# A change to a kernel

A Trainium2 kernel in raw Bass. Each change is traced through the code before it is run; then its result is given, and at the end why.

## The inputs

From the reference program:

~~~python
D_MODEL = 1024
BATCH = 1
SEQ = 512
DEPTH = 1
DEC_BATCH = 8
DEC_SEQ = 4
PAST_LEN = 4096
PAGE_SIZE = 128
MIX_WIDTH = D_MODEL
GROUP_W = MIX_WIDTH // 4
D_FF = 2816
NORM_EPS = 1e-6
A_CONV = 3
A_COLS = 3 * GROUP_W
B_CONV = 31
B_LN_EPS = 1e-5
B_COLS = 2 * GROUP_W
C_HEAD = 64
C_HEADS = GROUP_W // C_HEAD
C_DECAY_LORA = 32
C_A_LORA = 32
C_V_LORA = 16
C_G_LORA = 64
C_GN_EPS = 64e-5
C_COLS = 3 * GROUP_W + C_DECAY_LORA + C_A_LORA + C_G_LORA
POOL_WINDOWS = (2, 4, 8, 16)
POOL_GROUPS = len(POOL_WINDOWS)
POOL_GW = GROUP_W // POOL_GROUPS
POOL_BUF = max(POOL_WINDOWS) - 1
D_COLS = GROUP_W
IN_COLS = A_COLS + B_COLS + C_COLS + D_COLS
kernel_name = 'hymba_style_conv_rwkv7_pool_macaron_decoder_step'
~~~

The reference program's inputs, by name, type and shape:

~~~text
x_prompt: float32 [1, 512, 1024]
x_sample: float32 [8, 4, 1024]
state_conv_a: float32 [1, 8, 2, 256]
state_conv_b: float32 [1, 8, 30, 256]
state_shift_c: float32 [1, 8, 896]
state_wkv_c: float32 [1, 8, 4, 64, 64]
state_pool_d: float32 [1, 8, 15, 256]
ffn1_pre_g: float32 [1, 1024]
ffn1_post_g: float32 [1, 1024]
ffn1_w_gate: float32 [1, 1024, 2816]
ffn1_w_up: float32 [1, 1024, 2816]
ffn1_w_down: float32 [1, 2816, 1024]
mix_pre_g: float32 [1, 1024]
mix_post_g: float32 [1, 1024]
w_in: float32 [1, 1024, 2432]
w_out: float32 [1, 1024, 1024]
a_conv_w: float32 [1, 3, 256]
b_conv_w: float32 [1, 31, 256]
b_conv_b: float32 [1, 256]
b_ln_g: float32 [1, 256]
b_ln_b: float32 [1, 256]
c_mu: float32 [1, 896]
c_w0: float32 [1, 256]
c_w2: float32 [1, 32, 256]
c_a0: float32 [1, 256]
c_a2: float32 [1, 32, 256]
c_g2: float32 [1, 64, 256]
c_v0: float32 [0, 256]
c_v1: float32 [0, 256, 16]
c_v2: float32 [0, 16, 256]
c_k_k: float32 [1, 256]
c_k_a: float32 [1, 256]
c_r_k: float32 [1, 4, 64]
c_ln_g: float32 [1, 256]
c_ln_b: float32 [1, 256]
d_w: float32 [1, 4, 64, 64]
d_scale: float32 [1, 256]
ffn2_pre_g: float32 [1, 1024]
ffn2_post_g: float32 [1, 1024]
ffn2_w_gate: float32 [1, 1024, 2816]
ffn2_w_up: float32 [1, 1024, 2816]
ffn2_w_down: float32 [1, 2816, 1024]
~~~

## The kernel

This version passes the check below. Parts that the changes do not touch are left out, as marked.

~~~python
import numpy as np
from contextlib import ExitStack
import concourse.bass as bass
from concourse import mybir
F32 = mybir.dt.float32
F32R = mybir.dt.float32r
ALU = mybir.AluOpType
ACT = mybir.ActivationFunctionType
MUL, ADD, SUB = ALU.mult, ALU.add, ALU.subtract
P = 128
D = 1024
KD = D // P
NP_, NB, NT = 512, 8, 4
NS = NB * NT
N = NP_ + NS
H = N // 2
HP = NP_ - H
F = 2816
FT = F // P
# ... lines 20 to 28 left out
IN_TILES = (16, 12, 13, 10, 11, 14, 15, 17, 18, 6, 7, 8, 9, 4, 5, 0, 1, 2, 3)
NIN = len(IN_TILES)
# ... lines 31 to 46 left out
LORAW = 256
# ... lines 48 to 81 left out
def program(nc, a, o):
    with ExitStack() as ctx:
        sems = {}
        def S(name):
            if name not in sems:
                sems[name] = ctx.enter_context(nc.semaphore(name))
            return sems[name]
        def sb(name, shape, dt=F32):
            return ctx.enter_context(nc.sbuf_tensor(name, [P] + shape, dt))
        x = sb("x", [KD, N])
        XH = nc.sbuf_base + 31 & ~31
        xh, xl = sb("xh", [KD, N], F32R), sb("xl", [KD, N], F32R)
        RAW, SPL = 2, 4
        raw = sb("raw", [RAW, KD, P])
        WH = nc.sbuf_base + 31 & ~31
        wh, wl = sb("wh", [SPL, KD, P], F32R), sb("wl", [SPL, KD, P], F32R)
        con = sb("con", [NCON])
        par = sb("par", [NPAR])
        lora_w = sb("lora_w", [LORAW])
# ... lines 101 to 104 left out
        st2 = sb("st2", [4, 8])
# ... lines 106 to 133 left out
        kt = at("mix", "kt", [2, N])
# ... lines 135 to 146 left out
        lo, lo2 = lor[:, 0], lor[:, 1]
# ... lines 148 to 199 left out
        ps = ctx.enter_context(nc.psum_tensor("ps", [P, 8, 512], F32))
        def pair(n):
            return ps[:, 2 * n:2 * n + 2, 0:H]
# ... lines 203 to 206 left out
        ident, ones, hb = C_("ident"), C_("ones"), C_("hb")
        hsel = hb.rearrange("p (h c) -> p h c", h=2)[:, :, 0]
# ... lines 209 to 219 left out
        def split_hi(act, u0, i, s, k, skip=0, src=raw):
            loads = (u0 + s) // RAW + 1 - (SKIP % RAW == s % RAW and u0 + s > SKIP)
            act.wait_ge(S(f"w_full{s % RAW}"), i * 32 + 16 * loads)
            act.wait_ge(S("unit_done"), i * 4 + (u0 + s + 1))
# ... lines 224 to 229 left out
        def split_ready(pe, u0, i, s):
            pe.wait_ge(S("w_lo"), i * 4 + (u0 + s + 1 + RAW))
        def unit_done(eng, u0, i, s):
            eng.wait_ge(S("unit_done"), i * 4 + (u0 + s + 1 + SPL))
        def product(pe, out, s, order, right_h, right_l, before=None, opens=True, closes=True, parts=(0, 1)):
            for j in order:
                if before:
                    before(j)
                for left, right in ((wh, right_h), (wh, right_l), (wl, right_h)):
                    first, final = left is wh and right is right_h, left is wl
                    for n in parts:
                        last = pe.matmul(out[:, n], left[:, s, j], right[:, j, n * H:n * H + H], start=first and opens and j == order[0],
                                         stop=final and closes and j == order[-1])
            return last
        def tok(t):
            return slice(128 * t, 128 * t + 128) if t < 4 else slice(N - 128, N)
# ... lines 246 to 261 left out
        def root_act(act):
            act.wait_ge(S("n_first"), 1)
            act.activation(st[:, 1, 0:6], st2[:, 0, 0:6], ACT.Sqrt, scale=1.0 / D, bias=C_("eps", 1)).then_inc(S("n_root"), 1)
        def rb_act(act):
            act.wait_ge(S("n_spread"), 1)
            act.activation(halves(rb[:]), pair(3), ACT.Copy).then_inc(S("n_rb"), 1)
        def stats_dve(dve):
            dve.wait_ge(S("n_sum"), 1)
            dve.tensor_copy(st2[:, 0, 0:6], ps[:, 6, 0:6]).then_inc(S("n_first"), 1)
# ... lines 271 to 293 left out
        def half_root_act(act, n, h, second):
            if second:
                act.wait_ge(S("h_square"), 10 * (n // 2) + 5 * h + 5)
                act.activation(st2[:, 2, trio(h)], st2[:, 0, trio(h)], ACT.Sqrt, scale=1.0 / D, bias=C_("eps", 1)).then_inc(S("n_root"), 1)
# ... lines 298 to 305 left out
        def half_rec_dve(dve, n, h, second):
            root = st2[:, 2, trio(h)] if second else st[:, 1, trio(h)]
            dve.wait_ge(S("n_root"), mark(n, h, second) + 1)
            dve.reciprocal((st2[:, 3] if second else st[:, 2])[:, trio(h)], root).then_inc(S("n_rec"), 1)
        def square_dve(dve, n, h):
# ... lines 311 to 315 left out
            dve.scalar_tensor_tensor(u, ps[:, 2 + h, 3:6], c, r, MUL, MUL).then_inc(S("h_square"), 1)
            dve.wait_ge(S("h_square"), b + 1)
            dve.scalar_tensor_tensor(u, ps[:, 2 + h, 0:3], 2.0, u, MUL, ADD).then_inc(S("h_square"), 1)
# ... lines 319 to 381 left out
        def first_act(act):
            for k in range(KD):
                act.wait_ge(S(f"in_x{k}"), 16)
                act.activation(xh[:, k], x[:, k], ACT.Copy, scale=par_("g0", k)).then_inc(S("n_xh"), 1)
        def first_dve(dve, k):
            dve.wait_ge(S("n_xh"), k + 1)
            dve.scalar_tensor_tensor(xl[:, k], x[:, k], par_("g0", k), xh[:, k].bitcast(F32), MUL, SUB).then_inc(S("n_xl"), 1)
# ... lines 389 to 398 left out
        def high_act(act, n, h, k):
            c = part_of(h)
            act.wait_ge(S("h_x_new"), row(n, h, k) + 1 - KD)
            act.activation(xh[:, k, c], x[:, k, c], ACT.Copy, scale=par_(f"g{n + 1}", k)).then_inc(S("n_xh"), 1)
        def low_dve(dve, n, h, k):
            c = part_of(h)
            dve.wait_ge(S("n_xh"), row(n, h, k) + 1)
            dve.scalar_tensor_tensor(xl[:, k, c], x[:, k, c], par_(f"g{n + 1}", k), xh[:, k, c].bitcast(F32), MUL, SUB
# ... lines 407 to 415 left out
        def last_units_pe(pe, n, u0, first, order, right_h, right_l, free):
            for d in range(4, KD):
                split_ready(pe, u0, 0, first + d)
                free(d)
                product(pe, pair(d - 4), d - 4, order, right_h, right_l, parts=(0,)).then_inc(S("half_done"), 1)
            def second(d, lo, hi):
                return product(pe, pair(d - 4), d - 4, order[lo:hi], right_h, right_l, opens=lo == 0, closes=hi == KD, parts=(1,))
            if n == 5:
                second(4, 0, 5)
                half_sums_pe(pe, n, 0, 0)
                second(4, 5, KD).then_inc(S("unit_done"), 1)
                second(5, 0, 2)
                half_spread_pe(pe, n, 0, 0)
                second(5, 2, KD).then_inc(S("unit_done"), 1)
                second(6, 0, KD).then_inc(S("unit_done"), 1)
                second(7, 0, KD).then_inc(S("unit_done"), 1)
                return
            part = KD if n == 3 else 5
            second(4, 0, KD).then_inc(S("unit_done"), 1)
            last = second(5, 0, part)
            if part == KD:
                last.then_inc(S("unit_done"), 1)
            half_sums_pe(pe, n, 0, 0)
            if part < KD:
                second(5, part, KD).then_inc(S("unit_done"), 1)
# ... lines 441 to 443 left out
            second(6, 2, KD).then_inc(S("unit_done"), 1)
            second(7, 0, KD).then_inc(S("unit_done"), 1)
            half_spread_pe(pe, n, 0, 1)
        def ramp_pe(pe, n, u):
            def come(h, j):
                pe.wait_ge(S("n_xl"), row(n, h, j) + 1)
            pe.wait_ge(S("n_rb"), mark(n, 0, 0) + 1)
            for j in range(KD):
# ... lines 452 to 457 stand in the diff
                    half_sums_pe(pe, n, 1, 0)
                if j == 3:
                    half_sums_pe(pe, n, 1, 1)
                    half_spread_pe(pe, n, 1, 0)
                if j == 4:
                    pe.wait_ge(S("n_rb"), mark(n, 0, 1) + 1)
                    split_ready(pe, u, 0, 3)
                    product(pe, pair(3), 3, range(5), xh, xl, closes=False, parts=(0,))
                if j > 4:
                    product(pe, pair(3), 3, (j,), xh, xl, opens=False, closes=j == KD - 1, parts=(0,))
# ... lines 468 to 470 left out
            for j in range(KD - 2):
                come(1, j)
                for s in range(4):
                    product(pe, pair(s), s, (j,), xh, xl, opens=j == 0, closes=False, parts=(1,))
            for s in range(4):
                product(pe, pair(s), s, (KD - 2, KD - 1), xh, xl, None if s else lambda j: come(1, j), opens=False, parts=(1,)
                        ).then_inc(S("unit_done"), 1)
# ... lines 478 to 544 left out
        def final_dve(dve, leave_half):
# ... lines 546 to 550 left out
            def final_update(h, k):
                dve.wait_ge(S("n_spread"), mark(5, h) + 1)
                dve.scalar_tensor_tensor(tb3[:, k % 3, part_of(h)], f[:, k, part_of(h)], par_("g5", k), ps[:, 4 + h, 0:H], MUL, MUL
# ... lines 554 to 621 left out
        def fast_pool(pool, q, g):
            f0, nf = GROUPS[g]
            with pool.Fori(0, nf // 2) as i:
                for s in range(2):
                    n = 16 * q + f0 - FAST0 + s
                    gate, up = fast_raw(s, 0), fast_raw(s, 1)
# ... lines 628 to 631 left out
                    pool.tensor_tensor(sum_(1), sum_(0), gate[:, 0:4], SUB).then_inc(S("f_sum"), 1)
                    pool.wait_ge(S("f_lo"), i * 10 + (5 * n + 9))
                    pool.tensor_tensor(sum_(2), gate[:, 0:4], up[:, 0:4], SUB).then_inc(S("f_sum"), 1)
                    pool.wait_ge(S("f_sum"), i * 8 + (16 * q + 16 + 4 * n + 2))
                    pool.tensor_tensor(sum_(3), gate[:, 4:8], sum_(1), SUB).then_inc(S("f_sum"), 1)
        def fast_hi(act, q, g, i, s, k, u=None):
# ... lines 638 to 643 left out
            if u is not None:
                act.wait_ge(S("unit_done"), SPL + u - 4 + (1, 2, 2, 3, 4)[k])
            act.activation(left_to(wh, k), left_of(s, k), ACT.Copy).then_inc(S("f_hi"), 1)
        def fast_lo(dve, q, g, i, s, k):
            n = 16 * q + GROUPS[g][0] - FAST0 + s
            dve.wait_ge(S("f_hi"), i * 10 + (5 * n + k + 1))
            dve.tensor_tensor(left_to(wl, k), left_of(s, k), left_to(wh, k).bitcast(F32), SUB).then_inc(S("f_lo"), 1)
        def fast_pe(pe, q, g, i, s, dn):
            f0 = GROUPS[g][0]
            n = 16 * q + f0 - FAST0 + s
            pe.wait_ge(S("h_mul"), i * 2 + (FT * q + f0 + s + 1))
# ... lines 655 to 672 left out
        def fast_copy(act, q, g, i, s, k):
# ... lines 674 to 676 left out
            if k == 0:
                act.wait_ge(S("h_mul"), i * 2 + (FT * q + f0 + s + 1))
            if k == 3:
                act.wait_ge(S("h_lo"), i * 2 + (FT * q + f0 + s + 1))
# ... lines 681 to 687 left out
        def fast_gate(dve, q, g, i, s):
            n = 16 * q + GROUPS[g][0] - FAST0 + s
            dve.wait_ge(S("f_copy"), i * 8 + (4 * n + 4))
            dve.tensor_tensor(h32[:, s % 2, H:N], h32[:, s % 2, H:N], five[s % 2][:], ADD).then_inc(S("f_part"), 1)
            dve.wait_ge(S("f_done"), i * 14 + (7 * (n + 1) + 6))
            dve.tensor_tensor(silu[:, s % 2, H:N], fast_bank(s, 1), silu[:, s % 2, H:N], ADD).then_inc(S("gate"), 1)
        def fast_hidden(dve, q, g, i, s):
            f0 = GROUPS[g][0]
            n = 16 * q + f0 - FAST0 + s
            dve.wait_ge(S("silu"), i * 2 + (FT * q + f0 + s + 1))
# ... lines 698 to 700 left out
            dve.wait_ge(S("h_lo"), i * 2 + (FT * q + f0 + s + 1))
            dve.tensor_tensor(h32[:, s % 2, 0:H], silu[:, s % 2, 0:H], fast_bank(s, 0), MUL).then_inc(S("h_mul"), 1)
# ... lines 703 to 705 left out
        def fast_hidden_hi(act, q, g, i, s):
            act.wait_ge(S("h_mul"), i * 2 + (FT * q + GROUPS[g][0] + s + 1 + 2))
            act.activation(hidden_row(hh, i, s), h32[:, s % 2], ACT.Copy).then_inc(S("h_hi"), 1)
        def fast_hidden_lo(dve, q, g, i, s):
            dve.wait_ge(S("h_hi"), i * 2 + (FT * q + GROUPS[g][0] + s + 1))
            dve.tensor_tensor(hidden_row(hl, i, s), h32[:, s % 2], hidden_row(hh, i, s).bitcast(F32), SUB).then_inc(S("h_lo"), 1)
# ... lines 712 to 737 left out
        def slots_free(act, q, g, s):
            f0, nf = GROUPS[g]
            act.wait_ge(S("f_done"), 7 * (16 * q + f0 - FAST0 + nf) + (2, 4, 6, 7)[s])
            act.wait_ge(S("h_mul"), FT * q + f0 + nf - 1 + 1)
# ... lines 742 to 802 left out
        def rows_hi_act(act, q, k, u):
            act.wait_ge(S("q_row"), 8 * q + 4 + k + 1)
            act.wait_ge(S("unit_done"), SPL + u)
            act.activation(xh[:, k, 0:H], qb[:, 0, 0:H], ACT.Copy)
            act.activation(xh[:, 4 + k], qb[:, 1], ACT.Copy).then_inc(S("q_act"), 1)
        def rows_lo_dve(dve, q, k):
            dve.wait_ge(S("q_act"), 8 * q + 4 + k + 1)
            dve.tensor_tensor(xl[:, k, 0:H], qb[:, 0, 0:H], xh[:, k, 0:H].bitcast(F32), SUB)
            dve.tensor_tensor(xl[:, 4 + k], qb[:, 1], xh[:, 4 + k].bitcast(F32), SUB).then_inc(S("q_lo"), 1)
        def ffn_pool(pool, q, u0):
            done = S("f_sum")
            for k in range(4):
# ... lines 815 to 817 left out
                b11, b12, b21, b22 = qb[:, 0, 0:H], qb[:, 0, H:N], qb[:, 1, 0:H], qb[:, 1, H:N]
# ... lines 819 to 824 left out
            pool.wait_ge(S("unit_done"), SPL + u0 + 2 * GROUPS[0][1])
            for g in (1, 2):
                fast_pool(pool, q, g)
        def ffn_sp(sp, q, u0, begun=0):
            u = u0
            for g, (f0, nf) in enumerate(GROUPS):
                if g:
                    fast_sp(sp, q, g, u)
                    sp.wait_ge(S("f_lo"), 10 + 5 * (16 * q + f0 - FAST0 + nf - 1))
                    for s in range(2):
                        to = raw2[:, s, 0:nf, :].rearrange("p k n -> p (k n)")
                        sp.dma_start(to, a[f"w_d{q}_{g}"][s]).then_inc(S(f"w_full{s}"), 16)
                    sp.wait_ge(S("f_lo"), 10 + 5 * (16 * q + f0 - FAST0 + nf))
                    for s in range(2, KD):
                        load(sp, u, 0, s, a[f"w_d{q}_{g}"][s], nf)
# ... lines 840 to 845 left out
                with sp.Fori(0, 2) as i:
                    for s in range(4):
                        load(sp, u, i, s, a[f"w_d{q}_{g}"][bass.ds(i * 4 + s, 1)].rearrange("a p n -> p (a n)"), nf)
                u += KD
        def ffn_pe(pe, q, u0, n):
# ... lines 851 to 853 left out
            for s in range(0 if q else 4):
                split_ready(pe, u, 0, s)
                if s == 3:
                    pe.wait_ge(S("n_rb"), 1)
                if s == 2:
                    product(pe, pair(s), s, range(KD // 2), xh, xl, closes=False)
                    spread_root_pe(pe)
                    product(pe, pair(s), s, range(KD // 2, KD), xh, xl, opens=False).then_inc(S("unit_done"), 1)
                    continue
                product(pe, pair(s), s, range(KD), xh, xl, input_ready if s == 0 else None).then_inc(S("unit_done"), 1)
                if s == 1:
                    pe.wait_ge(S("in_con"), 48)
                    sums_pe(pe)
            for g, (f0, nf) in enumerate(GROUPS):
                if g:
                    with pe.Fori(0, nf // 2) as i:
                        for s in range(2):
                            fast_pe(pe, q, g, i, s, dn)
                else:
# ... lines 873 to 879 stand in the diff
                def hidden_ready(j):
                    pe.wait_ge(S("h_lo"), FT * q + f0 + j + 1 + 2)
                def down_free(d):
                    pe.wait_ge(S("d_out"), 20 * q + dn + d + 1)
                if g == 2:
                    for s in range(4):
                        split_ready(pe, u, 0, s)
                        pe.wait_ge(S("h_mul"), FT * q + f0 + nf + 2 - (s < 2))
                        down_free(s)
                        product(pe, pair(s), s, range(nf), hh, hl, hidden_ready if s == 0 else None
                                ).then_inc(S("unit_done"), 1)
                    last_units_pe(pe, 4 * q + 1, u, 0, range(nf), hh, hl, down_free)
                    continue
                with pe.Fori(0, 2) as i:
                    for s in range(4):
                        split_ready(pe, u, i, s)
                        pe.wait_ge(S("h_mul"), FT * q + f0 + nf + 2 - (s < 2))
                        pe.wait_ge(S("d_out"), i * 4 + (20 * q + dn + s + 1))
                        product(pe, pair(s), s, range(nf), hh, hl, hidden_ready if s == 0 else None
                                ).then_inc(S("unit_done"), 1)
                u += KD
                dn += KD
        def silu_act(act, q, i, f0, s):
# ... lines 903 to 908 stand in the diff
                dve.wait_ge(S("n_rb"), mark(3, 1, 1) + 1)
# ... lines 910 to 915 stand in the diff
            dve.tensor_tensor(halves(h32[:, s % 2]), halves(silu[:, s % 2]), pair(2 * (s % 2) + 1), MUL
                              ).then_inc(S("h_mul"), 1)
            hidden_split_dve(dve, q, i, f0, s)
        def hidden_split_dve(dve, q, i, f0, s):
            dve.wait_ge(S("h_mul"), i * 2 + (FT * q + f0 + s + 1 + 2))
            j = bass.ds(i * 2 + s, 1) if not isinstance(i, int) else slice(2 * i + s, 2 * i + s + 1)
            one = "p a n -> p (a n)"
            dve.tensor_copy(hh[:, j].rearrange(one), h32[:, s % 2]).then_inc(S("h_hi"), 1)
            dve.wait_ge(S("h_hi"), i * 2 + (FT * q + f0 + s + 1))
            dve.tensor_tensor(hl[:, j].rearrange(one), h32[:, s % 2], hh[:, j].rearrange(one).bitcast(F32), SUB
                              ).then_inc(S("h_lo"), 1)
        def down_dve(dve, q, u, g, d, n):
            if g == 2 and d >= 2:
                squares_dve(dve, n, d - 1)
            unit_done(dve, u, 0, d)
            if g == 0:
                dve.tensor_tensor(halves(f[:, d]), pair(d % 4), halves(rb[:]), MUL).then_inc(S("d_out"), 1)
            else:
                dve.wait_ge(S("d_out"), 20 * q + 4 + KD * (g - 1) + d + 1)
                dve.tensor_tensor(halves(f[:, d]), pair(d % 4), halves(f[:, d]), ADD).then_inc(S("d_out"), 1)
# ... lines 936 to 942 left out
        def ffn_act(act, q, u0, n):
# ... lines 944 to 947 left out
            for g, (f0, nf) in enumerate(GROUPS):
                if g:
                    fast_act(act, q, g, u)
                    if g == 2:
                        act.activation(st2[:, 1, 6:7], ones[:, 0:1], ACT.Sqrt)
# ... lines 953 to 958 left out
                    u += KD
                    continue
                for s in range(0 if q == 0 else 4, 4):
                    if s > 1:
                        split_hi(act, u, 0, s, KD)
                    if s == 3:
# ... lines 965 to 970 stand in the diff
                    split_hi(act, u + 4, s // 4, s % 4, KD)
                    if s % 2:
                        silu_act(act, q, s // 4, f0, 1 + s % 4 // 2)
                        sums_hi_act(act, q, s // 2)
                u += 2 * nf
                for s in range(KD):
# ... lines 977 to 982 left out
        def ffn_dve(dve, q, u0, n):
# ... lines 984 to 987 left out
            for g, (f0, nf) in enumerate(GROUPS):
# ... lines 989 to 991 left out
                        split_lo(dve, u, 0, s, nf)
                        down_dve(dve, q, u, g, s - 4, n)
                    u += KD
                    continue
                for s in range(0 if q == 0 else 4, 4):
                    if s > 1:
# ... lines 998 to 1006 stand in the diff
                    split_lo(dve, u + 4, s // 4, s % 4, KD)
                    if s % 2:
                        hidden_dve(dve, q, u, s // 4, f0, 1 + s % 4 // 2)
                        sums_lo_dve(dve, q, s // 2)
                    else:
                        rows_mul_dve(dve, q, s // 2, False)
                u += 2 * nf
                for s in range(KD):
                    split_lo(dve, u, 0, s, nf)
                    if s == 1:
                        hidden_dve(dve, q, u - 2 * nf, 0, f0, nf - 1)
# ... lines 1018 to 1025 left out
            def leave_half(h, d):
                if h:
                    unit_done(dve, u - KD, 0, d)
# ... lines 1029 to 1032 left out
                dve.tensor_tensor(f[:, d, c], ps[:, 2 * (d - 4) + h, 0:H], f[:, d, c], ADD).then_inc(S("f_half"), 1)
# ... lines 1034 to 1037 left out
        def in_pair(m):
            return m if m < 4 else m % 2
        OUT_D, OUT_A = 5, 4
        OUT0 = NIN + 1
        def in_out(eng, m):
            eng.wait_ge(S("in_dve"), m + 1)
# ... lines 1044 to 1047 left out
        def pieces(dst, m, at_, pad):
            src = pair(in_pair(m))
            return ((dst[:, pad:pad + H], src[:, 0], rb[:, 0:H]), (dst[:, pad + H:pad + NP_], src[:, 1, 0:HP], rb[:, H:NP_]),
                    (steps(dst, at_, pad), comp(src[:, 1, HP:H]), comp(rb[:, NP_:N])))
# ... lines 1052 to 1058 left out
        def mixer_sp(sp):
            for m in range(NIN):
# ... lines 1061 to 1064 left out
                if m == DD1 + 4:
                    sp.wait_ge(S("so"), 1)
                    sp.dma_start(o["o_shift"], so[:, 0:7 * (1 + NB)].rearrange("p (i c) -> p i c", i=7)).then_inc(S("out_d"), 16)
                    in_out(sp, DD1)
# ... lines 1069 to 1110 left out
        def mixer_pool(pool):
# ... lines 1112 to 1135 left out
            pool.wait_ge(S("lora"), 6)
# ... lines 1137 to 1208 left out
        def rows(c):
# ... lines 1210 to 1344 left out
        def chain_act(act, t, hop):
            k = t % 2
            two = "p (a b) -> p a b"
            if hop in ("in0", "in1"):
                c = int(hop[2])
                act.wait_ge(S("c_injob"), 2 * t + c + 1)
                act.activation(rhs[rows(c)], ps[rows(c), 4 + k, 0:256].rearrange(two, a=2), ACT.Copy).then_inc(S("c_in"), 1)
            if hop in ("u0", "u1"):
                c = int(hop[1])
                act.wait_ge(S("c_ujob"), 2 * t + c + 1)
                act.activation(uv[rows(c), k, :, c], ps[rows(c), 4 + k, 256:512].rearrange(two, a=2), ACT.Copy).then_inc(S("c_u"), 1)
# ... lines 1356 to 1363 left out
            if hop == "y":
                act.wait_ge(S("c_yjob"), t + 1)
                act.activation(yc[:, :, P * t:P * t + P], ps[:, 7, 0:256].rearrange(two, a=2), ACT.Copy).then_inc(S("y_out"), 1)
# ... lines 1367 to 1532 left out
        def q_act(act, step):
            if step == "b_silu":
                for p in range(2):
                    act.wait_ge(S("b_norm"), p + 1)
                    act.activation(yb[:, p], yb[:, p], ACT.Silu, bias=par_("bn", p)).then_inc(S("b_y"), 1)
            if step == "y0":
                unit_done(act, MIX0, 0, NIN - 1)
                in_out(act, NIN - 1)
# ... lines 1541 to 1568 left out
        def spread_samples(pool, n, rows, src):
            sel = con[rows, CCOL["bsel"]:CCOL["bsel"] + 8].unsqueeze(2).to_broadcast([NS, NB, C])
            return pool.tensor_tensor(ex[n][rows].rearrange("p (b c) -> p b c", c=C), src.unsqueeze(1).to_broadcast([NS, NB, C]), sel, MUL)
        def q_pool(pool, step, do):
            if step == "q0":
                pool.wait_ge(S("q0"), 2)
                for n in range(4):
                    p, h = divmod(n, 2)
                    do(spread_samples(pool, n, slice(NS, 2 * NS), qbkv[NS:2 * NS, p, 0, C * h:C * h + C]))
            if step == "q8":
                for n in range(4):
                    p, h = divmod(n, 2)
                    pool.wait_ge(S("q8"), p + 1)
                    do(spread_samples(pool, n, slice(0, NS), qtu[0:NS, p, C * h:C * h + C]))
                    pool.sem_inc(S("ex"), 1)
        def q_dve(dve, step):
# ... lines 1585 to 1588 left out
            for p in range(2):
                if step in ("q1", "q2"):
                    h = int(step[1]) - 1
                    wait_q(dve, 1 + h, p)
                    mask = C_("smask", 64, rows=NS).rearrange("p (k c) -> p k c", k=2)
# ... lines 1594 to 1603 left out
                if step == "q4":
                    wait_q(dve, 4, p)
                    idb = C_("ident", NS, rows=NS).unsqueeze(1).to_broadcast([NS, 2, NS])
# ... lines 1607 to 1629 left out
            if step == "b_mean":
                dve.wait_ge(S("b_mean"), 1)
                for p in range(2):
                    dve.scalar_tensor_tensor(halves(yb[:, p]), pair(1 - side(("b", 0))), -1.0 / G, halves(yb[:, p]), MUL, ADD).then_inc(S("b_cen"), 1)
# ... lines 1634 to 1636 left out
        Y_ORDER = (0, 1, 6, 7, 2, 3, 4, 5)
        y32 = (ya[:, 0], ya[:, 1], yb[:, 0], yb[:, 1], mixf[:, 4], mixf[:, 5], yd[:, 0], yd[:, 1])
        def split_y_hi(act, n):
            act.activation(xh[:, Y_ORDER[n]], y32[Y_ORDER[n]], ACT.Copy).then_inc(S("y_hi"), 1)
        def split_y_lo(dve, n):
            dve.wait_ge(S("y_hi"), n + 1)
            k = Y_ORDER[n]
# ... lines 1644 to 1674 stand in the diff
                        spread_pe(pe, 4 + 2 * p, 5 + 2 * p, p).then_inc(S("kk_spread"), 1)
                if m == 10:
                    for p in range(2):
                        pe.wait_ge(S("kk"), p + 1)
                        pe.wait_ge(S("rk"), p + 1)
                        for n in range(2):
                            last = pe.matmul((A, B)[p][:, n], hb, bo[:, p, n * H:n * H + H], start=True, stop=True)
                        last.then_inc(S("bo_sum"), 1)
                if m == 17:
                    pe.wait_ge(S("bonus"), 2)
                    for p in range(2):
                        pe.wait_ge(S("diff"), p + 1)
                        for n in range(2):
                            last = pe.matmul((A, B)[p][:, n], dwbd[:, p], yd[:, p, n * H:n * H + H], start=True, stop=True)
                        last.then_inc(S("d_map"), 1)
            in_out(pe, NIN - 2)
# ... lines 1691 to 1699 left out
            def part(m, order):
                product(pe, pair(m), (OUT0 + m) % 4, order, xh, xl, y_ready, opens=order[0] == Y_ORDER[0], closes=False)
            chain_pe(pe, 3, "in0")
            freed_all(pe, 0)
            split_ready(pe, MIX0, 0, OUT0)
# ... lines 1705 to 1716 left out
            split_ready(pe, MIX0, 0, OUT0 + 1)
# ... lines 1718 to 1720 left out
            for p in range(2):
                for n in range(2):
                    last = pe.matmul(pair(2 + p)[:, n], hb, yc[:, p, n * H:n * H + H], start=True, stop=True)
# ... lines 1724 to 1726 left out
            for p in range(2):
                for t in range(5):
                    c = (p * 5 + t) * 2
                    last = pe.matmul(ps[:, 4, c:c + 2], kt[:, p, tok(t)], hsel, start=True, stop=True)
# ... lines 1731 to 1737 left out
            for m in range(2):
                product(pe, pair(m), (OUT0 + m) % 4, late, xh, xl, y_ready, opens=False).then_inc(S("unit_done"), 1)
            for m in range(2, 4):
                split_ready(pe, MIX0, 0, OUT0 + m)
                product(pe, pair(m), (OUT0 + m) % 4, Y_ORDER, xh, xl).then_inc(S("unit_done"), 1)
            def out_free(m):
                pe.wait_ge(S("o_out"), m - 3)
            last_units_pe(pe, 3, MIX0, OUT0, Y_ORDER, xh, xl, out_free)
        def spread_pe(pe, big, small, p):
            for t in range(5):
                out, right = (ps[:, big, tok(t)], ident) if t < 4 else (ps[:, small, 0:NS], ident[:, P - NS:P])
# ... lines 1749 to 1752 left out
        def mixer_act(act):
            for m in range(3, NIN + 2):
# ... lines 1755 to 1757 left out
                if m >= 6:
                    split_hi(act, MIX0, 0, m if m < NIN else m + 1, KD, skip=m == NIN - 1)
                if m - 2 in (BG0, BG1):
                    in_out(act, m - 2)
                    act.activation(yb[:, m - 2 - BG0], yb[:, m - 2 - BG0], ACT.Sigmoid).then_inc(S("b_gate"), 1)
                if m == 19:
                    for p in range(2):
                        act.wait_ge(S("d_map"), p + 1)
                        act.activation(halves(yd[:, p]), pair(2 + p), ACT.Copy, scale=par_("ds", p)).then_inc(S("d_out_y"), 1)
                if m == 3:
                    act.wait_ge(S("xm"), 1)
                    act.activation(lo2[0:32], lo[0:32], ACT.Tanh)
                    act.activation(lo2[64:P], lo[64:P], ACT.Sigmoid).then_inc(S("lo2"), 1)
                if m == 5:
                    for p in range(2):
                        act.wait_ge(S("lora"), p + 1)
                        act.activation(halves(bt[:, p]), pair(2 + p), ACT.Sigmoid, bias=par_("w0", p)).then_inc(S("lora_out"), 1)
                if m == 6:
                    for p in range(2):
                        act.wait_ge(S("lora"), 2 + p + 1)
                        act.activation(halves(bh[:, p]), pair(2 + p), ACT.Sigmoid, bias=par_("a0", p)).then_inc(S("lora_out"), 1)
                if m == 7:
                    for p in range(2):
                        act.wait_ge(S("lora"), 4 + p + 1)
                        act.activation(halves(gg[:, p]), pair(2 + p), ACT.Copy).then_inc(S("lora_out"), 1)
# ... lines 1783 to 1789 stand in the diff
                    p = m - 9
                    act.wait_ge(S("dsum"), p + 1)
                    act.activation(pend[:, p, 0:NC_], ll[:, p, 0:NP_].rearrange("p (k c) -> p k c", c=C)[:, :, C - 1], ACT.Exp, scale=-CD)
                    act.activation(pend[:, p, NC_:], comp(ll[:, p, DT])[:, :, NT - 1], ACT.Exp, scale=-CD)
                    act.activation(kt[:, p], ll[:, p], ACT.Exp, scale=CD)
                    act.activation(bt[:, p], bt[:, p], ACT.Exp, scale=-CD)
# ... lines 1796 to 1808 left out
            for p in range(2):
                act.wait_ge(S("c_cen"), p + 1)
                act.activation(kt[:, p], yc[:, p], ACT.Square).then_inc(S("c_sq"), 1)
            act.wait_ge(S("c_sum"), 1)
            act.activation(st[:, 1, 0:20], ps[:, 4, 0:20], ACT.Sqrt, scale=1.0 / C, bias=C_("eps", 1, 2)).then_inc(S("c_root"), 1)
# ... lines 1814 to 1826 left out
        def mixer_dve(dve):
# ... lines 1828 to 1833 left out
            def fill(count):
                nonlocal taps
                for _ in range(count):
# ... lines 1837 to 1850 left out
            def shifted(n):
                j, w = C_TILE[n], n % 2
                dst = {LORA: lo, K0: kp[:, 0], K1: kp[:, 1], R0: ar[:, 0, 1], R1: ar[:, 1, 1], V0: v[:, 0], V1: v[:, 1]}[n]
                row, t_ = pc[:, j], tmp2[:, w]
                four = row[:, 513:].rearrange("p (b c) -> p b c", c=5)
                in_out(dve, n)
# ... lines 1857 to 1864 left out
            def pool_means():
                dve.wait_ge(S("pool_d"), 4)
                for g in range(4):
                    i, rows = g // 2, slice(64 * (g % 2), 64 * (g % 2) + 64)
                    s_ = (d1, d2)[g % 2][rows, i]
                    z, w = db[rows, i], con[rows, CCOL["wcol"] + i:CCOL["wcol"] + i + 1]
                    cnt = con[rows, CCOL["cnt"] + 16 * i:CCOL["cnt"] + 16 * i + 16]
                    dve.scalar_tensor_tensor(yd[rows, i, 16:NP_], s_[:, 31:527], w, z[:, 31:527], MUL, SUB)
                    dve.scalar_tensor_tensor(comp(yd[rows, i, DT]), steps(s_, 527, 15), w, steps(z, 527, 15), MUL, SUB)
                    do(dve.tensor_tensor(yd[rows, i, 0:16], s_[:, 15:31], cnt, MUL))
                    last = dve.tensor_tensor(yd[rows, i, 0:16], yd[rows, i, 0:16], z[:, 15:31], SUB)
# ... lines 1876 to 1879 left out
            def leave(n):
                unit_done(dve, MIX0, 0, n)
# ... lines 1882 to 1890 left out
                elif n in (AH0, AH1):
                    parts = pieces(ub[:, n - AH0], n, 514, 2)
                    in_out(dve, AC0 + n - AH0)
# ... lines 1894 to 1896 left out
                    parts = tuple((dst, dst, r) for dst, _, r in parts)
                elif n in (AB0, AB1):
                    ya_ = halves(ya[:, n - AB0])
                    do(dve.tensor_tensor(ya_, pair(in_pair(n)), ya_, MUL))
                    parts = ((ya_, ya_, halves(rb[:])),)
                else:
                    parts = ((halves(yb[:, n - BG0]), pair(in_pair(n)), halves(rb[:])),)
# ... lines 1904 to 1907 left out
            for m in range(2, NIN + 2):
                if m >= 6:
                    split_lo(dve, MIX0, 0, m if m < NIN else m + 1, KD, skip=m == NIN - 1)
# ... lines 1911 to 1931 left out
                if n in (AH0, AH1):
                    i = n - AH0
                    in_out(dve, n)
# ... lines 1935 to 1949 left out
                if m == 7:
                    for p in range(2):
                        dve.wait_ge(S("lora_out"), p + 1)
# ... lines 1953 to 1956 left out
                                          l1[:, :, C - 1:C].to_broadcast([P, NC_, C]), l1, SUB)
                        dve.tensor_tensor(comp(kh[:, p, DT]), l2[:, :, NT - 1:NT].to_broadcast([P, NB, NT]), l2, SUB
                                          ).then_inc(S("dsum"), 1)
                if m == 8:
                    for p in range(2):
                        dve.wait_ge(S("lora_out"), 4)
                        dve.wait_ge(S("xm"), 7)
# ... lines 1964 to 1969 stand in the diff
                    dve.reciprocal(st[:, 2, 0:20], st[:, 1, 0:20]).then_inc(S("kk_rec"), 1)
                if m == 10:
                    for p in range(2):
                        dve.wait_ge(S("kk_spread"), p + 1)
                        dve.tensor_tensor(ar[:, p, 0, 0:NP_], ps[:, 4 + 2 * p], ar[:, p, 0, 0:NP_], MUL)
                        dve.tensor_tensor(ar[:, p, 0, DT], ps[:, 5 + 2 * p, 0:NS], ar[:, p, 0, DT], MUL).then_inc(S("kk"), 1)
                        dve.wait_ge(S("kk"), p + 1)
                        do(dve.scalar_tensor_tensor(bh[:, p], ar[:, p, 0], -1.0, bh[:, p], MUL, MUL))
                if m == 12:
                    for p in range(2):
                        dve.wait_ge(S("bo_sum"), p + 1)
                        dve.tensor_tensor(halves(bo[:, p]), pair(2 + p), halves(v[:, p]), MUL).then_inc(S("bonus"), 1)
# ... lines 1982 to 1986 left out
                if m == 13:
                    for of, factor in ((sk, kt), (hk, kh)):
# ... lines 1989 to 2001 left out
                if m >= 15:
                    fill(2 if m < 17 else 3 if m < NIN + 1 else 0)
# ... lines 2004 to 2008 left out
            for p in range(2):
                dve.wait_ge(S("c_mean"), p + 1)
                dve.scalar_tensor_tensor(halves(yc[:, p]), pair(2 + p), -1.0 / C, halves(yc[:, p]), MUL, ADD).then_inc(S("c_cen"), 1)
# ... lines 2012 to 2015 left out
            for p in range(2):
                g = par_("cg", p)
                dve.wait_ge(S("c_spread"), p + 1)
                dve.scalar_tensor_tensor(yc[:, p, 0:NP_], ps[:, 4 + 2 * p], g, yc[:, p, 0:NP_], MUL, MUL)
                dve.scalar_tensor_tensor(yc[:, p, DT], ps[:, 5 + 2 * p, 0:NS], g, yc[:, p, DT], MUL, MUL).then_inc(S("c_norm"), 1)
# ... lines 2021 to 2025 left out
            for m in range(4):
# ... lines 2027 to 2030 left out
                unit_done(dve, MIX0, 0, OUT0 + m)
                dve.tensor_copy(halves(f[:, m]), pair(m)).then_inc(S("o_out"), 1)
# ... lines 2033 to 2037 left out
            def leave_half(h, d):
                if h:
                    unit_done(dve, MIX0, 0, OUT0 + d)
                else:
                    dve.wait_ge(S("half_done"), 4 + d - 3)
                dve.tensor_copy(f[:, d, part_of(h)], ps[:, 2 * (d - 4) + h, 0:H]).then_inc(S("f_half"), 1)
            hand_over_dve(dve, 3, FFN2, leave_half)
        @block.sync
        def _(sp):
# ... lines 2047 to 2066 left out
        def _(pe):
            pe.sem_inc(S("unit_done"), SPL)
# ... lines 2069 to 2076 left out
        def _(pool):
# ... lines 2078 to 2082 left out
        def _(act):
# ... lines 2084 to 2090 left out
            act.dma_start(lora_w[:], a["lora"]).then_inc(S("in_con"), 16)
# ... lines 2092 to 2103 left out
        def _(dve):
            dve.sem_inc(S("w_lo"), RAW)
            dve.sem_inc(S("h_mul"), 2)
            dve.sem_inc(S("h_lo"), 2)
# ... lines 2108 to 2121 left out
def pack(inp):
# ... lines 2123 to 2130 left out
        for g, (f0, nf) in enumerate(GROUPS):
# ... lines 2132 to 2134 left out
    rows = {"g0": "ffn1_pre_g", "g1": "ffn1_post_g", "g2": "mix_pre_g", "g3": "mix_post_g", "g4": "ffn2_pre_g",
# ... lines 2136 to 2157 left out
def unpack(r):
    y = r["y"].transpose(1, 0, 2).reshape(D, N).T
    out = [y[:NP_].reshape(1, NP_, D), y[NP_:].reshape(NB, NT, D)]
    def rows(v, n):
# ... lines 2162 to 2180 left out
~~~

## The check

Each version is built for the chip and then run in the instruction-level simulator with its race detector on. The run must end, and the outputs must be finite and agree with the reference within bounds. A version can fail by a data race, a semaphore race, a deadlock, NaN or inf, wrong values, a read of memory that it has not written, or a refusal by the build. The simulator fills memory that was never written with NaN and refuses most reads of bytes that still belong to an earlier tile.

## Change 1, to the kernel above

~~~diff
--- before.py
+++ after.py
@@ -452,6 +452,9 @@
                 come(0, j)
                 for s in range(3):
                     if j == 0:
+                        if n == 1 and s == 2:
+                            for _ in range(12):
+                                pe.matmul(pair(s)[:, 0], wh[:, 1, 0], xh[:, 0, 0:H], start=True, stop=True)
                         split_ready(pe, u, 0, s)
                     product(pe, pair(s), s, (j,), xh, xl, opens=j == 0, closes=j == KD - 1, parts=(0,))
                 if j == 2:
@@ -873,7 +876,10 @@
                     with pe.Fori(1, nf // 2) as i:
                         for s in range(4):
                             split_ready(pe, u, i, s)
-                            pe.wait_ge(S("h_mul"), i * 2 + (FT * q + f0 + s // 2 + 1))
+                            if s % 2:
+                                pe.wait_ge(S("h_mul"), i * 2 + (FT * q + f0 + s // 2 + 1))
+                            else:
+                                pe.wait_ge(S("gate"), i * 2 + (FT * q + f0 + s // 2 - 1))
                             pe.wait_ge(S("d_out"), 20 * q + dn + s + 1)
                             product(pe, pair(s), s, range(KD), xh, xl).then_inc(S("unit_done"), 1)
                     u += 2 * nf
@@ -903,6 +909,9 @@
             act.wait_ge(S("gate"), i * 2 + (FT * q + f0 + s + 1))
             act.activation(silu[:, s % 2], silu[:, s % 2], ACT.Silu).then_inc(S("silu"), 1)
         def hidden_dve(dve, q, u, i, f0, s):
+            first_gate_dve(dve, q, u, i, f0, s)
+            second_dve(dve, q, u, i, f0, s)
+        def first_gate_dve(dve, q, u, i, f0, s):
             unit_done(dve, u, i, 2 * s)
             dve.wait_ge(S("h_mul"), i * 2 + (FT * q + f0 + s + 1))
             if q:
@@ -910,6 +919,7 @@
             else:
                 dve.wait_ge(S("n_rb"), 1)
             dve.tensor_tensor(halves(silu[:, s % 2]), pair(2 * (s % 2)), halves(rb[:]), MUL).then_inc(S("gate"), 1)
+        def second_dve(dve, q, u, i, f0, s):
             unit_done(dve, u, i, 2 * s + 1)
             dve.wait_ge(S("silu"), i * 2 + (FT * q + f0 + s + 1))
             dve.wait_ge(S("h_lo"), i * 2 + (FT * q + f0 + s + 1))
@@ -965,6 +975,7 @@
                         root_act(act)
                         rb_act(act)
                 if q:
+                    act.activation(st2[:, 1, 7:8], ones[:, 0:1], ACT.Silu)
                     split_hi(act, u + 4, 0, 0, KD)
                 silu_act(act, q, 0, f0, 0)
                 for s in range(1 if q else 0, 2 * nf - 4):
@@ -998,9 +1009,10 @@
                         split_lo(dve, u, 0, s, KD)
                     if s == 3:
                         stats_dve(dve)
+                first_gate_dve(dve, q, u, 0, f0, 0)
                 if q:
                     split_lo(dve, u + 4, 0, 0, KD)
-                hidden_dve(dve, q, u, 0, f0, 0)
+                second_dve(dve, q, u, 0, f0, 0)
                 if q:
                     rows_mul_dve(dve, q, 0, False)
                 for s in range(1 if q else 0, 2 * nf - 4):
@@ -1644,31 +1656,39 @@
             dve.tensor_tensor(xl[:, k], y32[k], xh[:, k].bitcast(F32), SUB).then_inc(S("y_lo"), 1)
         def mixer_pe(pe):
             A, B = pair(2), pair(3)
+            def lora_pe(k, p, n):
+                rows = (slice(0, 32), slice(32, 64), slice(64, P))[k]
+                if p + n == 0:
+                    in_out(pe, 3)
+                    pe.wait_ge(S("lo2"), 1)
+                if k and n == 0:
+                    pe.wait_ge(S("lora_out"), 2 * k - 1 + p)
+                last = pe.matmul((A, B)[p][:, n], lora_w[rows, P * p:P * p + P], (lo if k == 1 else lo2)[rows, n * H:n * H + H],
+                                 start=True, stop=True)
+                if n:
+                    last.then_inc(S("lora"), 1)
+            def keys_sum_pe(t):
+                if t == 0:
+                    pe.wait_ge(S("lora_out"), 5)
+                    pe.wait_ge(S("kk_sq"), 2)
+                for p in range(2):
+                    c = (p * 5 + t) * 2
+                    last = pe.matmul(ps[:, 4, c:c + 2], kt[:, p, tok(t)], hsel, start=True, stop=True)
+                if t == 4:
+                    last.then_inc(S("kk_sum"), 1)
+            def between(m):
+                def before(j):
+                    if m in (5, 6, 7) and j % 2:
+                        lora_pe(m - 5, j // 4, j // 2 % 2)
+                    if m == 8 and j > 2:
+                        keys_sum_pe(j - 3)
+                return before
             ramp_pe(pe, 1, MIX0)
             for m in range(4, NIN):
                 split_ready(pe, MIX0, 0, m)
                 in_out(pe, {4: 0, 5: 1}.get(m, m - 2))
-                product(pe, pair(in_pair(m)), m % 4, range(KD), xh, xl).then_inc(S("unit_done"), 2 if m == NIN - 1 else 1)
-                if m in (4, 5, 6):
-                    rows = (slice(0, 32), slice(32, 64), slice(64, P))[m - 4]
-                    in_out(pe, 3)
-                    for p in range(2):
-                        pe.wait_ge(S("lo2"), 1)
-                        if m > 4:
-                            pe.wait_ge(S("lora_out"), 2 * (m - 4) - 1 + p)
-                        for n in range(2):
-                            last = pe.matmul((A, B)[p][:, n], lora_w[rows, P * p:P * p + P],
-                                             (lo if m == 5 else lo2)[rows, n * H:n * H + H], start=True, stop=True)
-                        last.then_inc(S("lora"), 1)
-                if m == 7:
-                    pe.wait_ge(S("lora_out"), 5)
-                    pe.wait_ge(S("kk_sq"), 2)
-                    for p in range(2):
-                        for t in range(5):
-                            c = (p * 5 + t) * 2
-                            last = pe.matmul(ps[:, 4, c:c + 2], kt[:, p, tok(t)], hsel, start=True, stop=True)
-                    last.then_inc(S("kk_sum"), 1)
-                if m == 8:
+                product(pe, pair(in_pair(m)), m % 4, range(KD), xh, xl, between(m)).then_inc(S("unit_done"), 2 if m == NIN - 1 else 1)
+                if m == 9:
                     pe.wait_ge(S("kk_rec"), 1)
                     pe.wait_ge(S("lora_out"), 6)
                     for p in range(2):
@@ -1783,7 +1803,7 @@
                     for p in range(2):
                         act.wait_ge(S("kkraw"), p + 1)
                         act.activation(kt[:, p], ar[:, p, 0], ACT.Square).then_inc(S("kk_sq"), 1)
-                if m == 8:
+                if m == 9:
                     act.wait_ge(S("kk_max"), 1)
                     act.activation(st[:, 1, 0:20], st[:, 0, 0:20], ACT.Sqrt).then_inc(S("kk_root"), 1)
                 if m in (9, 10):
@@ -1964,6 +1984,7 @@
                         do(dve.tensor_scalar(tmp2[:, p], bh[:, p], par_("ka", p), onemka[:, p:p + 1], MUL, ADD))
                         do(dve.tensor_tensor(kp[:, p], kp[:, p], tmp2[:, p], MUL))
                         dve.scalar_tensor_tensor(bo[:, p], ar[:, p, 1], par_("rk", p), kp[:, p], MUL, MUL).then_inc(S("rk"), 1)
+                if m == 9:
                     dve.wait_ge(S("kk_sum"), 1)
                     dve.tensor_scalar(st[:, 0, 0:20], ps[:, 4, 0:20], 1e-24, None, ALU.max).then_inc(S("kk_max"), 1)
                     dve.wait_ge(S("kk_root"), 1)
~~~

### Trace

1. The hunks in order:
 - `ramp_pe`: for n == 1, j == 0, s == 2, twelve extra matmuls go into `pair(2)[:, 0]` (bank 4). They read `wh[:, 1, 0]` and `xh[:, 0, 0:H]`, ahead of `split_ready(pe, u, 0, 2)`.
 - `ffn_pe` group 0 loop: for s = 0, 2 the wait on `h_mul` becomes a wait on `gate`.
 - `hidden_dve` is cut into `first_gate_dve` and `second_dve`.
 - `ffn_act`: for q = 1, a one-element Silu into `st2[:, 1, 7:8]`.
 - `ffn_dve`: the first gate moves ahead of `split_lo(dve, u + 4, 0, 0, KD)`.
 - `mixer_pe`: the lora matmuls (banks 4 to 7) move into products 5, 6, 7, the key sums (bank 4) into product 8, and the kk spread (banks 4 to 7) behind product 9.
 - `mixer_act`: the kk root moves from m == 8 to m == 9.
 - `mixer_dve`: the kk max and reciprocal move from m == 8 to m == 9.

2. Extra matmuls, operands. Slot 1 of `wh` is covered because the s = 1 pass ran `split_ready(pe, u, 0, 1)`. Its next writer waits on `unit_done` for that unit, which is incremented only at the end of the ramp. `xh[:, 0, 0:H]` was written by ACT before `low_dve` raised `n_xl`, and `come(0, 0)` waits for that. Both are F32R and written. The output is H = 272 fp32 columns, 1088 bytes, inside one bank.

3. Extra matmuls, output. Could something still read bank 4? The DVE leaves bank 4 of unit d = 6 (`ps[:, 2 * (d - 4) + h, 0:H]`, h = 0). The norm and then the x rows follow in a chain that ends in `n_xl`, so `come(0, 0)` is behind it. The spread is the remaining user. The n = 5 form reads `ps[:, 4 + h]` directly in `final_update`. For n = 1 the ramp first waits `n_rb` at `mark(n, 0, 0) + 1`, which points to an ACT copy into `rbp`; only `pair(3)` is held back until j == 4 for the second spread. The helper lines choosing the n = 1 bank are left out. The real product opens bank 4 at the same point, separated only by `split_ready(2)`. Its `start=True` overwrites the dummy values, and the Trainium skill's PSUM page says such a matmul clears the bits and overwrites. Values are safe; a small risk stays with the unseen lines.

4. `gate` threshold. Hidden row m = 2i + s//2 reuses the pair of row m - 2. `gate` carries no seed, as `silu_act` waits for row + 1. Row m - 2 finished means `gate` >= m - 1. The code gives `i * 2 + (FT * q + f0 + s // 2 - 1)`.
 - q = 0, i = 1, s = 0: 1; s = 2: 2.
 - q = 0, i = 2, s = 0: 3.
 - q = 1, i = 1, s = 0: 2 + 22 + 0 - 1 = 23, one above the 22 of the first FFN.
 The old value was two larger because `h_mul` is seeded with 2. The gate operation is the sole printed reader of `pair(0)` or `pair(2)` here; the odd pairs are read by the `h_mul` operation and keep their wait. The threshold is right on the first and last trips.

5. Moved first gate, q = 1. Its waits are unit u done, `h_mul` >= 23 and `n_rb` for (3, 1, 1). `h_mul` stands at 2 + 22 = 24. Does unit u need `split_lo(u + 4)`? The reverse holds: `split_hi(u + 4)` waits `unit_done` >= u + 5, which is SPL + u + 1, i.e. unit u finished. No cycle arises. ACT runs its Silu preload, `split_hi(u + 4)`, then `silu_act`; the DVE runs gate, `split_lo`, `second_dve`. The `silu` wait is met by ACT, which waits only on `gate`. For q = 0 the two halves stay adjacent.

6. Silu preload. `st2` is `[4, 8]`, so column 7 exists. Printed uses of row 1 touch only column 6, and `trio(h)` and 0:6 stop before it. `ones` comes from the constants, in use since the start. Closed.

7. Lora indices. `before(j)` at j = 1, 3, 5, 7 gives (p, n) = (0,0), (0,1), (1,0), (1,1). `lora` rises at n = 1 for each p: 2 in product 5, 4 in product 6, 6 in product 7. ACT at m == 5, 6, 7 waits for 1..2, 3..4, 5..6 and raises `lora_out` to 2, 4, 6. PE waits `2 * k - 1 + p`: 1, 2 for k = 1 and 3, 4 for k = 2. Each is the evacuation of that very pair. `in_out(pe, 3)` and `lo2` stand at p + n == 0, before the first write.

8. Open groups. Products 5, 6, 7 accumulate in `pair(1)`, `pair(0)`, `pair(1)`, banks 0 to 3, with lora in banks 4 to 7. A start there cannot clear the bits of the open group. Successive lora terms use different row strips in the same banks, but the `lora_out` waits lie between them.

9. Could a lora wait now cycle? Product 5 waits for `lo2`, which previously came before product 5, so it needs nothing of unit 5. Product 6 waits for ACT m == 5, fed by product 5. Product 7 waits for ACT m == 6, fed by product 6, with `split_hi(6)` already ahead of it. ACT at m == 7 runs `split_hi(7)` before waiting for `lora` 5, so product 7 can start. The DVE at m == 7 runs `split_lo(7)` first and needs only `lora_out` 1 and 2. Pool waits `lora` 6, now inside product 7; product 7 adds a need of `in_dve` 6, whose full chain is partly left out, but no printed wait leads it back to Pool.

10. Key sums in product 8: j = 3..7 gives t = 0..4, columns `(p * 5 + t) * 2` from 0 to 18, all twenty columns. At t = 0 PE waits `lora_out` 5 (ACT has read `pair(2)`) and `kk_sq` 2. The Square sits at ACT m == 7, ahead of `split_hi(8)`, so that order is sound. Product 8 is in `pair(0)`. `kk_sum` follows the final matmul; the Trainium skill's TensorE page states matmuls complete in program order, so all ten are done.

11. The kk chain at m == 9. DVE waits `kk_sum` from product 8, raises `kk_max`, then waits `kk_root`. ACT at m == 9 does `split_hi(9)`, waits `kk_max`, gives `kk_root`, and only afterwards writes `kt` with Exp. Does that Exp race with the sums reading `kt`? `kk_max` follows `kk_sum`, so it is ordered. PE after product 9 waits `kk_rec` and `lora_out` 6 and spreads; bank 4 was read by the DVE before `kk_rec`.

12. Consumers of the spread: DVE m == 10 waits `kk_spread`, needing only product 9. PE after product 10 waits `kk` p + 1 before `bo_sum` overwrites the pair, by which time the DVE has read banks 4/5 or 6/7. `kk` is made at DVE m == 10, which does not need anything PE issues after product 10. No cycle.

13. Lifetimes implied by `unit_done`: lora k = 2 used to precede unit 7's completion and still does, as it comes before the j = 7 matmuls; the key sums likewise precede unit 8's. Only the spread moved past unit 9, and its own semaphore guards it.

14. Weighing: every printed threshold fits its resource. The riskiest access is the dummy write to bank 4, closed by `come(0, j)` together with the `n_rb` wait, with the spread's bank unseen. The next is `kt` under Exp, closed by the `kk_max` wait. The forecast is a pass.

Verdict before the run: it passes the check (chance of passing: 80 in 100).

### Result

The version passed the check.

## Why change 1 passed

A near version failed with a data race:

~~~text
PsumBankConflict: PSUM bank conflict (core 0): DVE READ(ps) and the earlier PE WRITE(ps) both use PSUM bank 7, partitions 0-31, and nothing orders them: the earlier instruction is PE instruction #5437 and engine DVE is only synchronized with PE instructions through #5423.
Prior Instruction I-5385 :  PE Matmult out=[dt.float32@ps_set+3856:[[4096, 128], [1, 240]]] in=[dt.float32r@xh_set:[[4352, 128], [1, 240]], dt.float32r@wh_set:[[4096, 128], [1, 128]]] start_tensor_calc=True stop_tensor_calc=True tile_size=(128, 128) tile_position=(0, 0) 
[cut]
~~~

From that version to this one (the hunks that bear on the fault; 4 others are left out):

~~~diff
--- before.py
+++ after.py
@@ -874,12 +874,11 @@
                             fast_pe(pe, q, g, i, s, dn)
                 else:
-                    if q:
-                        split_ready(pe, u, 1, 0)
-                        for _ in range(14):
-                            pe.matmul(ps[:, 7, H:512], wh[:, 0, 0], xh[:, 0, 0:512 - H], start=True, stop=True)
                     with pe.Fori(1, nf // 2) as i:
                         for s in range(4):
                             split_ready(pe, u, i, s)
-                            pe.wait_ge(S("h_mul"), i * 2 + (FT * q + f0 + s // 2 + 1))
+                            if s % 2:
+                                pe.wait_ge(S("h_mul"), i * 2 + (FT * q + f0 + s // 2 + 1))
+                            else:
+                                pe.wait_ge(S("gate"), i * 2 + (FT * q + f0 + s // 2 - 1))
                             pe.wait_ge(S("d_out"), 20 * q + dn + s + 1)
                             product(pe, pair(s), s, range(KD), xh, xl).then_inc(S("unit_done"), 1)
~~~

It holds because each new PE write still waits for the last reader of its bank. The easiest place to break is the reuse of pairs in the group 0 loop. Row 1 reads `pair(3)`, banks 6 and 7, in `second_dve`. The next write there, at i = 1, s = 3, q = 1, waits `h_mul` >= 2 + 22 + 1 + 1 = 26 (first group's f0 is 0). That is the seed 2, the 22 rows of the first FFN and rows 0 and 1. Even units wait `gate` >= 23 and 24, because the `gate` operation is their printed reader.

The near version wrote `ps[:, 7, H:512]` fourteen times before the loop, behind only `split_ready(pe, u, 1, 0)`. That waits on `w_lo`, which the DVE raises in `split_lo(dve, u + 4, 0, 0, KD)`, ahead of its row 1 read. The message fits: offset 3856 = 7 * 512 + 272 with 240 columns, and PE #5437 is 14 past #5423. The DVE read is likely row 1's `pair(3)` read. The rule comes from the message, and the Trainium skill's PSUM page agrees: two engines on one bank and quadrant must be ordered, even at disjoint columns. The block is gone, and the remaining bank 7 product keeps its `h_mul` wait.

The trace in hindsight. The forecast was right. Step 4 decided it: recounted, the `gate` thresholds 1, 2 and 3 for q = 0 and 23 for q = 1 all match the finished row before. `GROUPS` is not printed, but the stride `16 * q` of the fast rows against `FT` = 22 implies 6 rows in group 0, so the loop has the trips i = 1 and 2, and the worked i = 2 is then its last. Steps 7 to 12 recount correctly: `lora` 2, 4, 6, `lora_out` 2, 4, 6, twenty key-sum columns, and the kk chain at m == 9.



Step 3 rests on left-out lines for the bank of the n = 1 spread, and step 9 on the left-out part of the `in_dve` chain. The pass settles both for the simulator only; a chip was not run.

To carry over. When filler matmuls or a relaxed wait are put before a product that reuses a PSUM bank, find the bank's last reader on another engine and check that the wait in front of the first write covers that reader, for example by its own increment or by a later compute instruction's increment on its engine; a wait for the weights such as `split_ready` need not, and disjoint columns do not help.
